# A change to a kernel

A Trainium2 kernel in raw Bass. Each change is traced through the code before it is run; then its result is given, and at the end why.

## The inputs

From the reference program:

~~~python
D_MODEL = 1024
BATCH = 1
SEQ = 2048
DEPTH = 2
N_A_LAYERS = DEPTH // 2
N_B_LAYERS = DEPTH - N_A_LAYERS
ALPHA = (2.0 * DEPTH) ** 0.25
BETA = (8.0 * DEPTH) ** -0.25
LN_EPS = 1e-5
A_HEADS = 4
A_DQK = D_MODEL // 8
A_DV = D_MODEL // 4
A_CHUNK = 64
A_PROJ = 2 * A_HEADS * A_DQK + 2 * A_HEADS * A_DV + 2 * A_HEADS
A_NORM_EPS = 1e-6
B_WINDOWS = (128, 512, 2048)
B_DILATIONS = (1, 4, 16)
B_GROUPS = 3
B_HEADS = 8
B_HEAD_DIM = 64
B_WIDTH = B_HEADS * B_HEAD_DIM
ROPE_THETA = 10000.0
MOE_GROUPS = 4
MOE_EXPERTS_PER_GROUP = 8
MOE_EXPERTS = MOE_GROUPS * MOE_EXPERTS_PER_GROUP
MOE_TOPK = 2
MOE_HIDDEN = D_MODEL // 4
MOE_BLOCK = 128
kernel_name = "yoco_mlstm_dilated_hmoe_deepnorm_adaln"
_drawn_inputs = setup_inputs
def setup_inputs(seed: int = 0) -> dict:
    key = jax.random.key(seed)
    ks = jax.random.split(key, 24)
    f32 = jnp.float32
    d = D_MODEL
    nrm = lambda k, shp: jax.random.normal(k, shp, f32)
    x = nrm(ks[0], (BATCH, SEQ, d))
    c = nrm(ks[1], (BATCH, d))
    offs = jax.random.randint(ks[2], (BATCH, 1), 0, 1024, dtype=jnp.int32)
    positions = (offs + jnp.arange(SEQ, dtype=jnp.int32)[None, :]).astype(jnp.int32)
    ada_w = nrm(ks[3], (DEPTH, d, 6 * d)) * (0.1 * d ** -0.5)
    ada_b = nrm(ks[4], (DEPTH, 6 * d)) * 0.01
    ln_g = 1.0 + 0.02 * nrm(ks[5], (DEPTH, 2, d))
    ln_b = 0.02 * nrm(ks[6], (DEPTH, 2, d))
    a_w_in = nrm(ks[7], (N_A_LAYERS, d, A_PROJ)) * d ** -0.5
    i_bias = 0.1 * nrm(ks[8], (N_A_LAYERS, A_HEADS))
    f_bias = jnp.linspace(3.0, 6.0, A_HEADS, dtype=f32)[None, :] + 0.1 * nrm(ks[9], (N_A_LAYERS, A_HEADS))
    a_b_gate = jnp.concatenate([i_bias, f_bias], axis=-1)
    a_norm_g = 1.0 + 0.02 * nrm(ks[10], (N_A_LAYERS, A_HEADS * A_DV))
    a_w_out = nrm(ks[11], (N_A_LAYERS, A_HEADS * A_DV, d)) * ((A_HEADS * A_DV) ** -0.5 * BETA)
    b_w_kv = nrm(ks[12], (d, 2 * B_GROUPS * B_WIDTH)) * d ** -0.5
    b_w_q = nrm(ks[13], (N_B_LAYERS, d, B_GROUPS * B_WIDTH)) * d ** -0.5
    b_w_o = nrm(ks[14], (N_B_LAYERS, B_WIDTH, d)) * (B_WIDTH ** -0.5 * BETA)
    moe_w_r1 = nrm(ks[15], (DEPTH, d, MOE_GROUPS)) * d ** -0.5
    moe_b_r1 = 0.01 * nrm(ks[16], (DEPTH, MOE_GROUPS))
    moe_w_r2 = nrm(ks[17], (DEPTH, d, MOE_EXPERTS)) * d ** -0.5
    moe_b_r2 = 0.01 * nrm(ks[18], (DEPTH, MOE_EXPERTS))
    moe_w_gate = nrm(ks[19], (DEPTH, MOE_EXPERTS, d, MOE_HIDDEN)) * d ** -0.5
    moe_w_up = nrm(ks[20], (DEPTH, MOE_EXPERTS, d, MOE_HIDDEN)) * d ** -0.5
    moe_w_down = nrm(ks[21], (DEPTH, MOE_EXPERTS, MOE_HIDDEN, d)) * (MOE_HIDDEN ** -0.5 * BETA)
    return {"x": x, "c": c, "positions": positions, "ada_w": ada_w, "ada_b": ada_b,
            "ln_g": ln_g, "ln_b": ln_b, "a_w_in": a_w_in, "a_b_gate": a_b_gate, "a_norm_g": a_norm_g,
            "a_w_out": a_w_out, "b_w_kv": b_w_kv, "b_w_q": b_w_q, "b_w_o": b_w_o,
            "moe_w_r1": moe_w_r1, "moe_b_r1": moe_b_r1, "moe_w_r2": moe_w_r2, "moe_b_r2": moe_b_r2,
            "moe_w_gate": moe_w_gate, "moe_w_up": moe_w_up, "moe_w_down": moe_w_down}
def setup_inputs(seed=0):
    import zlib
    import numpy as np
    out = dict(_drawn_inputs(seed))
    spreads = {}
    factors = {'ada_b': 3.64, 'a_norm_g': 18.5, 'moe_b_r1': 8.0, 'moe_b_r2': 6.613}
    for name, (base, spread) in spreads.items():
        noise = np.random.default_rng([zlib.crc32(name.encode()), seed]).standard_normal(out[name].shape)
        drawn = base * np.exp(spread * noise) if base else spread * noise
        out[name] = __import__('jax').numpy.asarray(drawn.astype(out[name].dtype))
    for name, factor in factors.items():
        out[name] = (out[name] * factor).astype(out[name].dtype)
    return out
~~~

## The kernel

This version passes the check below. Parts that the changes do not touch are left out, as marked.

~~~python
from contextlib import ExitStack
import numpy as np
import concourse.bass as bass
from concourse import mybir
F32 = mybir.dt.float32
F32R = mybir.dt.float32r
I32 = mybir.dt.int32
U32 = mybir.dt.uint32
ALU = mybir.AluOpType
ACT = mybir.ActivationFunctionType
AX_X = mybir.AxisListType.X
ds = bass.ds
P = 128
D = 1024
S = 2048
DEPTH = 2
NT = S // P
KD = D // P
ALPHA = (2.0 * DEPTH) ** 0.25
LN_EPS = 1e-5
AH, DQK, DV = 4, D // 8, D // 4
# ... lines 22 to 26 left out
G, BH, DH = 3, 8, 64
BW = BH * DH
# ... lines 29 to 33 left out
NE = MG * ME
# ... lines 35 to 39 left out
CH = 512
# ... lines 41 to 62 left out
def settle(eng, waited):
    eng.sem_inc(waited, 1)
def wait_from(eng, sem, count):
    if not (isinstance(count, int) and count <= 0):
        eng.wait_ge(sem, count)
# ... lines 68 to 71 left out
    def step(i, parity, whole):
        for stage, lead in stages:
            if whole or 0 <= i + lead < NT:
                stage(i + lead, (parity + lead) % 2)
# ... lines 76 to 83 left out
    def __init__(self, nc, name):
        self.nc, self.name, self.stack, self.sems = nc, name, ExitStack(), []
    def sb(self, name, shape, dtype=F32):
        return self.stack.enter_context(self.nc.sbuf_tensor(f"{self.name}_{name}", shape, dtype))
    def ps(self, name, shape, dtype=F32):
        return self.stack.enter_context(self.nc.psum_tensor(f"{self.name}_{name}", shape, dtype))
    def sem(self, name):
        s = self.stack.enter_context(self.nc.semaphore(f"{self.name}_{name}"))
        self.sems.append(s.num)
        return s
# ... lines 94 to 105 left out
class RopeTables:
    def __init__(self, nc, d, ph):
        HH = DH // 2
# ... lines 109 to 115 left out
    def load(self, sp):
        d = self.d
        sp.dma_start(self.pos[:, :], d["positions"].rearrange("b (c p) -> p (b c)", p=P), allow_slow_non_contiguous=True).then_inc(self.p_in, 16)
        sp.dma_start(self.freq[:, :], d["consts"][:, C_FREQ:C_FREQ + DH // 2]).then_inc(self.p_in, 16)
    def finish(self, sp):
        sp.wait_ge(self.cs_ready, 1)
        sp.dma_start(self.d["cs"], self.cs[:, :, :, :].rearrange("p a c e -> p (a c e)")).then_inc(self.cs_stored, 16)
        sp.wait_ge(self.cs_stored, 16)
    def sines(self, act):
        act.wait_ge(self.r_ready, 1)
        self.nc.scalar.activation(self.cs[:, :, :, :], self.turns[:, :, :, :], ACT.Sin).then_inc(self.cs_ready, 1)
    def angles(self, dve):
# ... lines 128 to 146 left out
        dve.drain()
        lim = 3.1415925
# ... lines 149 to 155 stand in the diff
        cond = ph.sb("cond", [P, KD])
        ones = ph.sb("ones", [P, 1])
        w = ph.sb("w", [P, WB, KD, CH])
        b = ph.sb("b", [1, WB, CH])
        part = ph.sb("part", [P, 2, CH])
        row = ph.sb("row", [1, 2, CH])
        acc = [ph.ps(f"acc{j}", [P, CH]) for j in range(2)]
        c_in, cond_ready, part_ready = ph.sem("c_in"), ph.sem("cond_ready"), ph.sem("part_ready")
        w_in = [ph.sem(f"w_in{j}") for j in range(WB)]
# ... lines 165 to 180 stand in the diff
                    sp.dma_start(w[:, j, :, :], w_dram[:, :, ds(n * CH, CH)]).then_inc(w_in[j], 16)
# ... lines 182 to 193 stand in the diff
                    act.dma_start(d["mod"][0:1, ds(n * CH, CH)], row[:, j % 2, :]).then_inc(stored[j % 2], 16)
                chunks(act, step)
                for j in range(2):
                    act.wait_ge(stored[j], 16 * NCH // 2 + 16)
            @block.tensor
            def _(pe):
                pe.wait_ge(cond_ready, 1)
                def step(n, j):
                    pe.wait_ge(w_in[j], (n - j) * (32 // WB) + 32)
                    pe.wait_ge(row_ready, n + (WB - 1))
# ... lines 204 to 206 left out
                    pe.wait_ge(part_ready, n + 2)
                    nc.tensor.matmul(out, ones[:, :], part[:, j % 2, :], start=False, stop=True).then_inc(acc_ready, 1)
                chunks(pe, step)
            @block.vector
            def _(dve):
                for j in range(2):
# ... lines 213 to 219 stand in the diff
                    for k in range(KP, KD):
                        last, out = k == KD - 1, part[:, j % 2, :]
                        if k == KP:
                            ins = nc.vector.tensor_scalar(out, w[:, j, k, :], cond[:, k:k + 1], None, ALU.mult)
                        else:
                            ins = nc.vector.scalar_tensor_tensor(out, w[:, j, k, :], cond[:, k:k + 1], out, ALU.mult, ALU.add)
                        if last:
                            ins.then_inc(part_ready, 1)
                        else:
                            dve.drain()
                    dve.wait_ge(acc_ready, n + 1)
                    dve.wait_ge(stored[j % 2], 8 * (n - j % 2) + 16)
                    nc.vector.tensor_tensor(row[:, j % 2, :], acc[j % 2][0:1, :], b[:, j, :], ALU.add).then_inc(row_ready, 1)
# ... lines 233 to 235 left out
        eng.dma_start(cols[:, j, :], d["mod"][l, kind * D:(kind + 1) * D].rearrange("(p k) -> p k", k=KD)).then_inc(sem, 16)
class FirstWeights:
    WK, NPF = 2, KD // 2
    def __init__(self, nc):
        self.w = nc.sbuf_tensor("first_w", [P, self.NPF, self.WK, CH], F32).__enter__()
        self.w_in = [nc.semaphore(f"first_w_in{n}").__enter__() for n in range(self.NPF)]
    def load(self, sp, w_dram, col0):
        rows = w_dram.rearrange("(p k) n -> p k n", k=KD)
        for n in range(self.NPF):
            sp.dma_start(self.w[:, n, :, :], rows[:, n * self.WK:(n + 1) * self.WK, col0:col0 + CH]).then_inc(self.w_in[n], 16)
    def wait(self, eng, n, first):
        eng.wait_ge(self.w_in[n % self.NPF], 16 * (first + n // self.NPF + 1))
def project_qk(nc, d, fw):
    NM = S // MACRO
    NGT = 2 * AH
    WC = 2 * QK + NGT
    RING = AH
    with Phase(nc, "pqk") as ph:
        wst = ph.sb("wst", [P, KD, WC - QK])
        ws = ph.sb("ws", [P, 2, KD, WC], F32R)
        bias = ph.sb("bias", [NGT, 1])
        full = ph.sb("full", [P, KD, MACRO])
        hT = ph.sb("hT", [P, 2, 2, KD, MACRO], F32R)
        out = ph.sb("out", [P, 2 * AH, MACRO])
# ... lines 260 to 265 stand in the diff
        WK = 2
        NP = KD // WK
        wk_in = [ph.sem(f"wk_in{g}") for g in range(NP)]
        h_in, hi_ready, lo_ready = ph.sem("h_in"), ph.sem("hi_ready"), ph.sem("lo_ready")
        w_dram = d["a_w_in"][0].rearrange("(p k) n -> p k n", k=KD)
        def macros(eng, step):
# ... lines 272 to 276 left out
        with nc.Block() as block:
            @block.sync
            def _(sp):
                for g, k in enumerate(range(0, KD, WK)):
# ... lines 281 to 286 stand in the diff
                    tok = ds(m * MACRO, MACRO)
                    sp.wait_ge(q_ev, AH * m + AH)
                    settle(sp, waited)
                    sp.dma_start(d["qkT"][0:AH, :, tok].rearrange("h p t -> p h t"), out[:, 0:AH, :]).then_inc(st_q, 16)
                    sp.wait_ge(k_ev, AH * m + AH)
                    settle(sp, waited)
                    sp.dma_start(d["qkT"][AH:2 * AH, :, tok].rearrange("h p t -> p h t"), out[:, AH:2 * AH, :]).then_inc(st_k, 16)
                    sp.wait_ge(g_ev, m + 1)
# ... lines 295 to 300 stand in the diff
            def _(pe):
                def product(out_bank, cols, j, pieces=None):
                    for k in range(KD):
                        if pieces is not None and k % WK == 0:
                            pe.wait_ge(wlo_ready, pieces + k // WK + 1)
# ... lines 306 to 321 left out
            def _(act):
# ... lines 323 to 326 left out
                def load(m):
                    act.dma_start(full[:, :, :], d["hT"][:, :, ds(m * MACRO, MACRO)].rearrange("k p t -> p k t")).then_inc(h_in, 16)
                load(0)
                for g in range(NP):
                    fw.wait(act, g, 4)
                    rows = slice(g * WK, (g + 1) * WK)
                    nc.scalar.activation(ws[:, 0, rows, 0:QK], fw.w[:, g, :, :], ACT.Copy).then_inc(whi_ready, 1)
                rows_hi(0, 0)
                for g in range(NP):
                    act.wait_ge(wk_in[g], 32)
                    rows = slice(g * WK, (g + 1) * WK)
                    nc.scalar.activation(ws[:, 0, rows, QK:WC], wst[:, rows, :], ACT.Copy).then_inc(whi_ready, 1)
                def step(m, j):
                    if not (isinstance(m, int) and m == NM - 1):
                        act.wait_ge(lo_ready, m + 1)
# ... lines 342 to 347 stand in the diff
                            wait_from(act, st_q, 16 * m)
                        nc.scalar.activation(out[:, h, :], mm[h][:, :], ACT.Copy).then_inc(q_ev, 1)
                macros(act, step)
            @block.vector
            def _(dve):
                def weights_lo(cut, before):
                    for g in range(NP):
                        dve.wait_ge(whi_ready, before + g + 1)
                        rows = slice(g * WK, (g + 1) * WK)
                        raw = wst[:, rows, :] if before else fw.w[:, g, :, :]
                        nc.vector.tensor_tensor(ws[:, 1, rows, cut], raw, ws[:, 0, rows, cut], ALU.subtract).then_inc(wlo_ready, 1)
                def rows_lo(m, j):
                    dve.wait_ge(hi_ready, m + 1)
                    nc.vector.tensor_tensor(hT[:, j, 1, :, :], full[:, :, :], hT[:, j, 0, :, :], ALU.subtract).then_inc(lo_ready, 1)
# ... lines 362 to 365 left out
                def step(m, j):
# ... lines 367 to 372 left out
                        nc.vector.tensor_scalar(out[:, AH + h, :], mm[h][:, :], DQK ** -0.5, None, ALU.mult).then_inc(k_ev, 1)
# ... lines 374 to 379 stand in the diff
def gate_rows(nc, d):
    with Phase(nc, "gr") as ph:
# ... lines 382 to 398 left out
        g_in, c_in, out_done = ph.sem("g_in"), ph.sem("c_in"), ph.sem("out_done")
# ... lines 400 to 475 left out
def mlstm(nc, d, mw):
    with Phase(nc, "ml") as ph:
# ... lines 478 to 480 left out
        og = ph.sb("og", [P, 2, D])
# ... lines 482 to 486 left out
        dk = ph.sb("dk", [P, 2, 2, AH])
# ... lines 488 to 494 stand in the diff
        sc = ph.sb("sc", [P, 2, AH, P])
# ... lines 496 to 501 left out
        ht = ph.sb("ht", [P, 2, AH, DV])
# ... lines 503 to 506 left out
        bN = [ph.ps(f"bN{i}", [P, 2, DV]) for i in range(2)]
        bU = [ph.ps(f"bU{i}", [P, 2, DV]) for i in range(2)]
        c_in, k_ready = ph.sem("c_in"), ph.sem("k_ready")
        qk_in = [ph.sem(f"qk_in{j}") for j in range(2)]
        v_in = [ph.sem(f"v_in{j}") for j in range(2)]
        og_in = [ph.sem(f"og_in{j}") for j in range(2)]
# ... lines 513 to 519 stand in the diff
            def _(sp):
                def load_qk(c, j):
                    wait_from(sp, sc_ready, c - 1)
                    settle(sp, waited)
                    tok = ds(c * P, P)
                    sp.dma_start(q[:, j, :, :], d["qkT"][0:AH, :, tok].rearrange("h p t -> p h t")).then_inc(qk_in[j], 16)
                    sp.dma_start(kT[:, j, :, :], d["qkT"][AH:2 * AH, :, tok].rearrange("h p t -> p h t")).then_inc(qk_in[j], 16)
                def load_v(c, j):
                    wait_from(sp, upd_ready, c - 1)
                    settle(sp, waited)
                    sp.dma_start(v[:, j, :, :].rearrange("p h e -> p (h e)"), d["vo"][ds(c * P, P), 0:D]).then_inc(v_in[j], 16)
                def load_og(c, j):
                    wait_from(sp, y_ready, c - 1)
                    settle(sp, waited)
                    sp.dma_start(og[:, j, :], d["vo"][ds(c * P, P), D:2 * D]).then_inc(og_in[j], 16)
                def store(c, j):
                    sp.wait_ge(y_ready, c + 1)
                    settle(sp, waited)
                    sp.dma_start(d["y"][ds(c * P, P), :], y[:, j, :]).then_inc(stored[j], 16)
                sp.dma_start(rowbm[:, :], d["rowbm"]).then_inc(c_in, 16)
                sp.dma_start(colq[:, :, :, :].rearrange("p c q h -> p (c q h)"), d["colq"]).then_inc(c_in, 16)
                sp.dma_start(decay[:, :, :, :].rearrange("p a h c -> p (a h c)"), d["decay"]).then_inc(c_in, 16)
# ... lines 542 to 548 stand in the diff
                skewed(sp, [(load_v, 2), (load_qk, 3), (load_og, 0), (load_later, 0), (store, -2)])
                for j in range(2):
# ... lines 551 to 557 stand in the diff
                    wait_from(pe, iw_ready, c)
                    wait_from(pe, kw_ready, c)
                    pe.wait_ge(qk_in[j], 16 * (c - j) + 32)
                    for h in range(AH):
                        ins = nc.tensor.matmul(bR[:, h, :], sel[:, h, :], rowbm[:, ds(c * P, P)], start=True, stop=True)
# ... lines 563 to 567 left out
                def numerators(c, j):
# ... lines 569 to 572 left out
                    wait_from(pe, ht_ready, c)
# ... lines 574 to 578 left out
                    for h in range(AH):
                        ins = nc.tensor.matmul(bD[:, AH + h:AH + h + 1], kw[:, j, h, :], ones[:, :], start=True, stop=True)
                    ins.then_inc(num_ready, 1)
                    for h in range(AH):
                        ins = nc.tensor.matmul(bU[h // 2][:, h % 2, :], kw[:, j, h, :], v[:, j, h, :], start=True, stop=True)
                    ins.then_inc(upd_ready, 1)
# ... lines 585 to 591 stand in the diff
                    wait_from(act, sc_ready, c)
                    for h in range(AH):
# ... lines 594 to 602 left out
                def root(c, j):
                    act.wait_ge(v_ready, c + 1)
# ... lines 605 to 611 stand in the diff
                skewed(act, [(weights, 1), (own_weights, 1), (divide, 0), (root, -1)])
            @block.vector
            def _(dve):
                nc.vector.memset(C[:, :, :], 0.0)
# ... lines 616 to 622 stand in the diff
                        ins = nc.vector.scalar_tensor_tensor(C[:, h, :], C[:, h, :], dk[:, j, 1, h:h + 1], bU[h // 2][:, h % 2, :], ALU.mult, ALU.add)
                    ins.then_inc(state_ready, 1)
                def columns(c, j):
                    wait_from(dve, state_ready, c - 1)
                    nc.vector.tensor_copy(cq[:, j, :, :], colq[:, ds(c, 1), :, :])
# ... lines 628 to 657 left out
                def normalise(c, j):
# ... lines 659 to 661 left out
                    for h in range(AH):
                        ins = nc.vector.tensor_scalar(ht[:, j, h, :], ht[:, j, h, :], mv[:, j, h, 0:1], std[:, j, 2, h:h + 1], ALU.subtract, ALU.mult)
# ... lines 664 to 680 stand in the diff
        for stage, lead in stages:
            if 0 <= i + lead < NT:
                stage(i + lead, (i + lead) % 2)
class MixerWeights:
    def __init__(self, nc, stack, l):
        self.l, self.K = l, KD if l == 0 else BW // P
        self.w = stack.enter_context(nc.sbuf_tensor(f"mw{l}_w", [P, self.K, D], F32))
# ... lines 688 to 698 stand in the diff
        pool.wait_ge(self.gain_in, 16)
        nc.gpsimd.tensor_scalar(self.gain[:, :], self.gain[:, :], 1.0, None, ALU.add)
        pool.drain()
        for n, (rows, cut) in enumerate(self.pieces):
            pool.wait_ge(self.w_in[n], 16)
            part = self.w[:, rows, cut]
            nc.gpsimd.tensor_tensor(part, part, self.gain[:, cut].rearrange("p (o n) -> p o n", o=1).to_broadcast([P, 2, CH]), ALU.mult).then_inc(self.wg_ready, 1)
def after_mixer(nc, d, l, mw):
    K = KD if l == 0 else BW // P
    W = K * P
    TB = 4
    with Phase(nc, f"am{l}") as ph:
        w, gain, w_in, gain_in, wg_ready, pieces = mw.w, mw.gain, mw.w_in, mw.gain_in, mw.wg_ready, mw.pieces
        ws = ph.sb("ws", [P, 2, K, D], F32R)
        wr = ph.sb("wr", [P, KD, NR])
        br = ph.sb("br", [1, NR])
        ones = ph.sb("ones", [1, P])
# ... lines 716 to 728 left out
        if l:
# ... lines 730 to 734 left out
            og = ph.sb("og", [P, 2, BW])
# ... lines 736 to 738 left out
        acc = [[ph.ps(f"acc{j}{i}", [P, CH]) for i in range(2)] for j in range(2)]
# ... lines 740 to 745 left out
        y_ready, e_in, e_ready, coef_ready, og2_ready, o_used = (ph.sem(s) for s in ("y_ready", "e_in", "e_ready", "coef_ready", "og2_ready", "o_used"))
# ... lines 747 to 752 left out
        with nc.Block() as block:
# ... lines 754 to 838 left out
            def _(act):
# ... lines 840 to 844 left out
                act.dma_start(norm[:, 0, :], d["ln_g"][l, 0:1, :].to_broadcast([P, D])).then_inc(norm_in, 16)
                act.dma_start(norm[:, 1, :], d["ln_b"][l, 0:1, :].to_broadcast([P, D])).then_inc(norm_in, 16)
                def weights_hi(some):
                    for n in some:
                        rows, cut = pieces[n]
# ... lines 850 to 857 stand in the diff
                def branch_weights(c, j):
                    if c % TB == 0:
                        act.wait_ge(e_in, c // TB + 1)
                        part = coef[:, c // TB % 2, :, :, :]
                        nc.scalar.activation(part, part, ACT.Exp).then_inc(e_ready, 1)
                def third_branch(c, j):
                    q, r = c // TB, c % TB
                    act.wait_ge(coef_ready, q + 1)
                    if c >= 2:
                        act.wait_ge(y_ready, c - 1)
                    for h in range(BH):
                        ins = nc.scalar.activation(og2[:, j, h * DH:(h + 1) * DH], o[:, q % 2, r, 2, h * (DH + 2):h * (DH + 2) + DH], ACT.Copy,
                                                   scale=coef[:, q % 2, r, 2, h:h + 1])
# ... lines 871 to 894 left out
            def _(dve):
                v = nc.vector
                v.memset(ones[:, :], 1.0).then_inc(ones_ready, 1)
# ... lines 898 to 900 left out
                def weights_lo(some):
# ... lines 902 to 908 stand in the diff
                def branch_maxima(c, j):
# ... lines 910 to 921 left out
                def branch_coefs(c, j):
# ... lines 923 to 926 left out
                    part = coef[:, q % 2, :, :, :]
# ... lines 928 to 1006 left out
        before = ph.sb("before", [P, P])
        ones = ph.sb("ones", [P, P])
        tokf = ph.sb("tokf", [P, NT])
        rows = ph.sb("rows", [P, P])
# ... lines 1011 to 1045 left out
        rank, total = ph.ps("rank", [P, NT, NE]), ph.ps("total", [P, NT, NE])
# ... lines 1047 to 1068 left out
            def _(act):
                act.wait_ge(e_in, 1)
                nc.scalar.activation(eg[:, :, :], eg[:, :, :], ACT.Exp).then_inc(e_out, 1)
                act.wait_ge(d_in, 1)
                nc.scalar.activation(ex[:, :], dif[:, :], ACT.Exp).then_inc(d_out, 1)
            @block.tensor
            def _(pe):
                pe.wait_ge(both_ready, 1)
                nc.tensor.matmul(rank[:, :, :], before[:, :], both[:, :, :], start=True, stop=True)
                nc.tensor.matmul(total[:, :, :], ones[:, :], both[:, :, :], start=True, stop=True).then_inc(rank_ready, 1)
                for n in range(2 * NT):
                    pe.wait_ge(hot_ready, n + 1)
                    ins = nc.tensor.matmul(slot[:, :, :], ohr[:, n, :], ohb[:, n, :, :], start=(n == 0), stop=(n == 2 * NT - 1))
                ins.then_inc(slot_acc, 1)
# ... lines 1083 to 1181 left out
def experts(nc, d, l):
    JH = HID // P
    with Phase(nc, f"ex{l}") as ph:
# ... lines 1185 to 1193 left out
        WB = 4
# ... lines 1195 to 1204 left out
        acc = [ph.ps(f"acc{i}", [P, CH]) for i in range(2)]
# ... lines 1206 to 1209 left out
        w_in = ph.sem("w_in")
        gu_in = [ph.sem(f"gu_in{j}") for j in range(WB)]
        wd_in, stored = ([ph.sem(f"{n}{j}") for j in range(2)] for n in ("wd_in", "stored"))
        whi_ready, wlo_ready = ph.sem("whi_ready"), ph.sem("wlo_ready")
        x_in = d["pool_dma"](f"ex{l}")
        views = [d[n][l].rearrange("e (p k) n -> e p k n", p=P) for n in ("moe_w_gate", "moe_w_up", "moe_w_down")]
        with nc.Block() as block:
# ... lines 1217 to 1246 left out
                def step(b, j):
                    if not (isinstance(b, int) and b < 2):
                        pool.wait_ge(htp_ready, b - 1)
                    nc.gpsimd.tensor_copy(tokb[:, j:j + 1], tok[:, ds(b, 1)])
                    pool.drain()
                    nc.gpsimd.indirect_dma_start(out=xg[:, j, :], out_offset=None, in_=d["x1"],
                                                 in_offset=bass.IndirectOffsetOnAxis(ap=tokb[:, j:j + 1], axis=0)).then_inc(x_in[j], 16)
# ... lines 1254 to 1334 left out
                def store(b, j):
                    act.wait_ge(y_dve, b + 2)
                    settle(act, waited)
                    act.dma_start(d["ybuf"][ds(b * P, P), :], y[:, j, :]).then_inc(stored[j], 16)
# ... lines 1339 to 1359 left out
            def _(dve):
# ... lines 1361 to 1371 left out
                def output(b, j):
# ... lines 1373 to 1375 left out
                    for half in range(2):
                        cut = slice(half * CH, (half + 1) * CH)
# ... lines 1378 to 1401 left out
                with dve.Fori(0, (NB - 3) // 2) as i:
                    for j in range(2):
                        step(i * 2 + j + 1, (j + 1) % 2, False, False)
                step(NB - 2, 1, False, False)
# ... lines 1406 to 1411 stand in the diff
        self.nc, self.d, CW = nc, d, self.CW
        self.c, self.cond, self.ones = ph.sb("m_c", [P, KD]), ph.sb("m_cond", [P, KD]), ph.sb("m_ones", [P, 1])
        self.w, self.b = ph.sb("m_w", [P, 2, KD, CW]), ph.sb("m_b", [1, 6 * D])
        self.part, self.row = ph.sb("m_part", [P, 2, CW]), ph.sb("m_row", [1, 2, CW])
        self.acc = ph.ps("m_acc", [P, CW])
        self.m_in, self.m_cond_ready, self.part_ready, self.row_ready, self.acc_ready, self.m_waited = (
            ph.sem(s) for s in ("m_in", "m_cond_ready", "m_part_ready", "m_row_ready", "m_acc_ready", "m_waited"))
        self.w_in, self.row_st = ([ph.sem(f"m_{n}{j}") for j in range(2)] for n in ("w_in", "row_st"))
    def sync_start(self, sp):
        sp.dma_start(self.c[:, :], self.d["c"].rearrange("b (p k) -> (b p) k", k=KD)).then_inc(self.m_in, 16)
        sp.dma_start(self.b[:, :], self.d["ada_b"][1:2, :]).then_inc(self.m_in, 16)
    def sync_stages(self, sp):
        CW, w_dram = self.CW, self.d["ada_w"][1].rearrange("(p k) n -> p k n", k=KD)
        def load(c, j):
            wait_from(sp, self.part_ready, c - 1)
            settle(sp, self.m_waited)
            sp.dma_start(self.w[:, j, :, :], w_dram[:, :, ds(c * CW, CW)]).then_inc(self.w_in[j], 16)
        def store(c, j):
            sp.wait_ge(self.row_ready, c + 1)
            settle(sp, self.m_waited)
            sp.dma_start(self.d["mod"][1:2, ds(c * CW, CW)], self.row[:, j, :]).then_inc(self.row_st[j], 16)
        return [(load, 2), (store, -1)]
    def sync_end(self, sp):
        for j in range(2):
            sp.wait_ge(self.row_st[j], 16 * NT // 2)
    def scalar_start(self, act):
        act.wait_ge(self.m_in, 32)
        self.nc.scalar.activation(self.cond[:, :], self.c[:, :], ACT.Silu).then_inc(self.m_cond_ready, 1)
    def tensor_stages(self, pe):
        def total(c, j):
            pe.wait_ge(self.part_ready, c + 1)
            wait_from(pe, self.row_ready, c)
            self.nc.tensor.matmul(self.acc[0:1, :], self.ones[:, :], self.part[:, j, :], start=True, stop=True).then_inc(self.acc_ready, 1)
        return [(total, 0)]
    def vector_start(self, dve):
        self.nc.vector.memset(self.ones[:, :], 1.0)
        dve.drain()
        dve.wait_ge(self.m_cond_ready, 1)
    def vector_stages(self, dve):
# ... lines 1451 to 1460 left out
        def add_bias(c, j):
            dve.wait_ge(self.acc_ready, c + 1)
            wait_from(dve, self.row_st[j], 8 * (c - j))
            v.tensor_tensor(self.row[:, j, :], self.acc[0:1, :], self.b[:, ds(c * self.CW, self.CW)], ALU.add).then_inc(self.row_ready, 1)
        return [(add_bias, -1), (partial, 0)]
class Combine:
    def __init__(self, nc, d, l, ph, lead=0, x2_used=None):
# ... lines 1468 to 1476 left out
        self.cb_in, self.ysum_ready, self.y_used, self.v_ready, self.std_ready, self.x2_ready, self.waited = (
            ph.sem(s) for s in ("cb_in", "ysum_ready", "y_used", "v_ready", "std_ready", "x2_ready", "cb_waited"))
        self.x1_in, self.stored = ([ph.sem(f"{n}{j}") for j in range(2)] for n in ("x1_in", "stored"))
        self.y_in = d["pool_dma"](f"cb{l}")
    def sync_start(self, sp):
        d, l = self.d, self.l
        sp.dma_start(self.dest[:, :, :].rearrange("p c j -> p (c j)"), d["dest"]).then_inc(self.cb_in, 16)
        sp.dma_start(self.norm[:, 0, :], d["ln_g"][l, 1:2, :].to_broadcast([P, D])).then_inc(self.cb_in, 16)
        sp.dma_start(self.norm[:, 1, :], d["ln_b"][l, 1:2, :].to_broadcast([P, D])).then_inc(self.cb_in, 16)
    def sync_stages(self, sp):
        def load(c, j):
            wait_from(sp, self.x2_ready, c - 1)
            settle(sp, self.waited)
            sp.dma_start(self.x1[:, j, :], self.d["x1"][ds(c * P, P), :]).then_inc(self.x1_in[j], 16)
        def store(c, j):
            sp.wait_ge(self.x2_ready, c + 1)
            settle(sp, self.waited)
            sp.dma_start(self.out[ds(c * P, P), :], self.x2[:, j, :]).then_inc(self.stored[j], 16)
        return [(load, self.lead + 2), (store, self.lead - 1)]
    def sync_end(self, sp):
        for j in range(2):
            sp.wait_ge(self.stored[j], 16 * NT // 2)
# ... lines 1499 to 1516 left out
    def vector_start(self, dve):
        dve.wait_ge(self.cb_in, 48)
# ... lines 1519 to 1547 left out
def combine(nc, d, l):
    RB = 4
# ... lines 1550 to 1562 left out
        x1_in, stored = [ph.sem(f"x1_in{j}") for j in range(RB)], [ph.sem(f"stored{j}") for j in range(2)]
# ... lines 1564 to 1568 left out
                def load(c, j):
                    if c >= RB:
                        sp.wait_ge(z_ready, c - RB + 1)
                    sp.dma_start(x1[:, c % RB, :], d["x1"][c * P:(c + 1) * P, :]).then_inc(x1_in[c % RB], 16)
# ... lines 1573 to 1576 left out
                def store(c, j):
                    sp.wait_ge(x2_ready, c + 1)
                    sp.dma_start(d["out"][0][c * P:(c + 1) * P, :], x2[:, j, :]).then_inc(stored[j], 16)
# ... lines 1580 to 1609 left out
                def total(c, j):
                    dve.wait_ge(y_in[c % RB], 32 * (c // RB) + 32)
                    v.tensor_tensor(z[:, j, :], y[:, c % RB, 0, :], y[:, c % RB, 1, :], ALU.add).then_inc(y_used, 1)
                    dve.drain()
                    dve.wait_ge(x1_in[c % RB], 16 * (c // RB) + 16)
                    v.scalar_tensor_tensor(z[:, j, :], x1[:, c % RB, :], ALPHA, z[:, j, :], ALU.mult, ALU.add).then_inc(z_ready, 1)
# ... lines 1616 to 1627 left out
def project(nc, d, which, fw):
    first_layer = which == "vo"
    turned_in = which in ("v", "q")
    fused, roped_out, modulated = which == "k", which in ("k", "q"), which in ("vo", "q")
    HH = DH // 2
    NBK = 2 * AH * DV // CH if first_layer else G
    WC = NBK * CH
    with Phase(nc, f"p{which}") as ph:
        ws = ph.sb("ws", [P, 2, KD, WC], F32R)
        WK = 2
# ... lines 1638 to 1641 left out
        (c_in, cols_ready, whi_ready, wlo_ready, tp_ready, full_ready, hi_ready, lo_ready, mm_ready, ev, roped_ready, rt_ready, rT_ready, csb_ready, waited) = (
            ph.sem(s) for s in ("c_in", "cols_ready", "whi_ready", "wlo_ready", "tp_ready", "full_ready", "hi_ready", "lo_ready", "mm_ready", "ev",
                                "roped_ready", "rt_ready", "rT_ready", "csb_ready", "waited"))
# ... lines 1645 to 1649 left out
        if roped_out:
            cs = ph.sb("cs", [P, 2, NT, HH])
            csb = ph.sb("csb", [P, 2, HH])
            part = ph.sb("part", [P, 4, G, BH, HH])
            roped = ph.sb("roped", [P, G, BH, 2, HH])
            rT = ph.sb("rT", [P, G, 4, P])
            rt = [ph.ps(f"rt{i}", [P, 4, P]) for i in range(G)]
        else:
# ... lines 1658 to 1664 stand in the diff
        w_dram = w_dram if which in ("k", "v") else w_dram[0]
        out_dram = {"vo": "vo", "k": "kT", "v": "v", "q": "qT"}[which]
        full_st, ones_ready = ph.sem("full_st"), ph.sem("ones_ready")
        w_rows = w_dram.rearrange("(p k) n -> p k n", k=KD)
# ... lines 1669 to 1677 left out
        with nc.Block() as block:
            @block.sync
            def _(sp):
# ... lines 1681 to 1689 left out
                def load(c, j):
                    wait_from(sp, (full_ready if modulated else lo_ready) if turned_in else tp_ready, c - 1)
                    settle(sp, waited)
                    if turned_in:
                        sp.dma_start(xT(j), d["x2T"][:, :, ds(c * P, P)].rearrange("k p t -> p k t")).then_inc(x_in[j], 16)
                    else:
                        sp.dma_start(x[:, j, :], x_dram[ds(c * P, P), :]).then_inc(x_in[j], 16)
                def store(c, j):
                    sp.wait_ge(ev, NBK * c + NBK)
                    settle(sp, waited)
                    sp.dma_start(d[out_dram][ds(c * P, P), :], vo[:, j, :, :].rearrange("p g n -> p (g n)")).then_inc(st[j], 16)
# ... lines 1701 to 1900 left out
def attention(nc, d, mw):
    NBLK = S // P
    PER = NBLK // 2
# ... lines 1904 to 1954 left out
        (c_in, s_ready, m_ready, p_ready, t_ready, pT_act, pT_dve, pv_ready, o_ready) = (
            ph.sem(s) for s in ("c_in", "s_ready", "m_ready", "p_ready", "t_ready", "pT_act", "pT_dve", "pv_ready", "o_ready"))
        in_sem, stored = ([ph.sem(f"{n}{j}") for j in range(2)] for n in ("in", "stored"))
# ... lines 1958 to 1971 left out
                def store(hpi):
                    g, hp, par = hpi // HP, hpi % HP, hpi % 2
                    sp.wait_ge(o_ready, PER * (hpi + 1))
                    src = o[:, par, :, :, :].rearrange("p j h e -> p j (h e)")
                    for s_, t_ in zip(split(src, g), by_block(d["o"][g][:, hp * OW:(hp + 1) * OW], g)):
                        sp.dma_start(t_, s_).then_inc(stored[par], 16)
# ... lines 1978 to 1987 left out
            def _(pool):
                mw.fold_gate(nc, pool)
# ... lines 1990 to 2144 left out
~~~

## The check

Each version is built for the chip and then run in the instruction-level simulator with its race detector on. The run must end, and the outputs must be finite and agree with the reference within bounds. A version can fail by a data race, a semaphore race, a deadlock, NaN or inf, wrong values, a read of memory that it has not written, or a refusal by the build. The simulator fills memory that was never written with NaN and refuses most reads of bytes that still belong to an earlier tile.

## Change 1, to the kernel above

~~~diff
--- before.py
+++ after.py
@@ -149,7 +149,7 @@
         v.tensor_scalar(turns[:, :, :, :], rem[:, :, :, :], lim, -lim, ALU.min, ALU.max)
         dve.drain().then_inc(self.r_ready, 1)
 def modulation(nc, d, fw):
-    NCH = 6 * D // CH
+    NCH = 2 * D // CH
     WB, KP = 4, KD // 2
     with Phase(nc, "mod") as ph:
         c_sb = ph.sb("c", [P, KD])
@@ -165,16 +165,13 @@
         acc_ready, row_ready = ph.sem("acc_ready"), ph.sem("row_ready")
         stored, waited = [ph.sem(f"stored{j}") for j in range(2)], ph.sem("waited")
         w_dram = d["ada_w"][0].rearrange("(p k) n -> p k n", k=KD)
-        tables = RopeTables(nc, d, ph)
         def chunks(eng, step):
-            with eng.Fori(0, NCH // WB) as i:
-                for j in range(WB):
-                    step(i * WB + j, j)
+            for n in range(NCH):
+                step(n, n % WB)
         with nc.Block() as block:
             @block.sync
             def _(sp):
                 sp.dma_start(c_sb[:, :], d["c"].rearrange("b (p k) -> (b p) k", k=KD)).then_inc(c_in, 16)
-                tables.load(sp)
                 sp.sem_inc(row_ready, WB)
                 def step(n, j):
                     sp.wait_ge(row_ready, n + 1)
@@ -182,12 +179,10 @@
                     sp.dma_start(b[:, j, :], d["ada_b"][0:1, ds(n * CH, CH)]).then_inc(w_in[j], 16)
                 chunks(sp, step)
                 fw.load(sp, d["a_w_in"][0], 2 * QK)
-                tables.finish(sp)
             @block.scalar
             def _(act):
                 act.wait_ge(c_in, 16)
                 nc.scalar.activation(cond[:, :], c_sb[:, :], ACT.Silu).then_inc(cond_ready, 1)
-                tables.sines(act)
                 def step(n, j):
                     act.wait_ge(row_ready, n + (WB + 1))
                     settle(act, waited)
@@ -213,7 +208,6 @@
                     dve.sem_inc(stored[j], 16)
                 nc.vector.memset(ones[:, :], 1.0)
                 dve.drain().then_inc(part_ready, 1)
-                tables.angles(dve)
                 dve.wait_ge(cond_ready, 1)
                 def step(n, j):
                     dve.wait_ge(w_in[j], (n - j) * (32 // WB) + 32)
@@ -260,6 +254,7 @@
         gates = ph.sb("gates", [NGT, MACRO])
         mm = [ph.ps(f"mm{i}", [P, MACRO]) for i in range(RING)]
         gt = ph.ps("gt", [P, MACRO])
+        tables = RopeTables(nc, d, ph)
         whi_ready, wlo_ready, mm_ready, q_ev, k_ev, g_ev, g_done = (
             ph.sem(s) for s in ("whi_ready", "wlo_ready", "mm_ready", "q_ev", "k_ev", "g_ev", "g_done"))
         b_in, st_q, st_k, st_g, waited = (ph.sem(s) for s in ("b_in", "st_q", "st_k", "st_g", "waited"))
@@ -281,6 +276,7 @@
                     sp.dma_start(wst[:, k:k + WK, 0:QK], w_dram[:, k:k + WK, QK:2 * QK]).then_inc(wk_in[g], 16)
                     sp.dma_start(wst[:, k:k + WK, QK:WC - QK], w_dram[:, k:k + WK, A_PROJ - NGT:A_PROJ]).then_inc(wk_in[g], 16)
                 sp.dma_start(bias[:, :], d["a_b_gate"][0].rearrange("(h o) -> h o", o=1)).then_inc(b_in, 16)
+                tables.load(sp)
                 sp.wait_ge(wlo_ready, NP)
                 fw.load(sp, d["b_w_kv"], 0)
                 def store(m, j):
@@ -295,6 +291,7 @@
                     settle(sp, waited)
                     sp.dma_start(d["gates"].rearrange("g h t -> (g h) t")[:, tok], gates[:, :]).then_inc(st_g, 16)
                 macros(sp, store)
+                tables.finish(sp)
                 for s in (st_q, st_k, st_g):
                     sp.wait_ge(s, 16 * NM)
             @block.tensor
@@ -342,6 +339,8 @@
                         settle(act, waited)
                         load(m + 1)
                         rows_hi(m + 1, 1 - j)
+                    else:
+                        tables.sines(act)
                     for h in range(AH):
                         act.wait_ge(mm_ready, 2 * AH * m + h + 1)
                         if h == 0:
@@ -374,6 +373,8 @@
                     dve.wait_ge(g_done, m + 1)
                     wait_from(dve, st_g, 16 * m)
                     nc.vector.tensor_scalar(gates[:, :], gt[0:NGT, :], bias[:, 0:1], None, ALU.add).then_inc(g_ev, 1)
+                    if isinstance(m, int) and m == 0:
+                        tables.angles(dve)
                 macros(dve, step)
 QU, QEM, QWS = range(3)
 NQT = 3
@@ -488,7 +489,6 @@
         sel = ph.sb("sel", [AH, AH, P])
         ident = ph.sb("ident", [P, P])
         causal = ph.sb("causal", [P, P])
-        ng = ph.sb("ng", [P, D])
         ones = ph.sb("ones", [P, 1])
         dw = ph.sb("dw", [P, AH, P])
         iwb = ph.sb("iwb", [P, AH, P])
@@ -513,7 +513,7 @@
         stored = [ph.sem(f"stored{j}") for j in range(2)]
         scores_ready, dwin_ready, dw_ready, iw_ready, kw_ready = (ph.sem(x) for x in ("scores_ready", "dwin_ready", "dw_ready", "iw_ready", "kw_ready"))
         sc_ready, num_ready, upd_ready, state_ready = (ph.sem(x) for x in ("sc_ready", "num_ready", "upd_ready", "state_ready"))
-        rden_ready, ht_ready, hn_ready, ng_done, y_ready, waited = (ph.sem(x) for x in ("rden_ready", "ht_ready", "hn_ready", "ng_done", "y_ready", "waited"))
+        rden_ready, ht_ready, hn_ready, y_ready, waited = (ph.sem(x) for x in ("rden_ready", "ht_ready", "hn_ready", "y_ready", "waited"))
         cq_ready, v_ready, std_ready = ph.sem("cq_ready"), ph.sem("v_ready"), ph.sem("std_ready")
         with nc.Block() as block:
             @block.sync
@@ -542,7 +542,6 @@
                 sp.dma_start(sel[:, :, :], d["consts"][0:AH, C_SEL:C_SEL + AH * P].rearrange("k (h p) -> k h p", h=AH)).then_inc(c_in, 16)
                 sp.dma_start(ident[:, :], d["consts"][:, C_ID:C_ID + P]).then_inc(c_in, 16)
                 sp.dma_start(causal[:, :], d["consts"][:, C_CAUSAL:C_CAUSAL + P]).then_inc(c_in, 16)
-                sp.dma_start(ng[:, :], d["a_norm_g"][0:1, :].to_broadcast([P, D])).then_inc(c_in, 16)
                 def load_later(c, j):
                     if isinstance(c, int) and c == 0:
                         mw.load(sp, d)
@@ -551,7 +550,7 @@
                     sp.wait_ge(stored[j], 16 * NT // 2)
             @block.tensor
             def _(pe):
-                pe.wait_ge(c_in, 16 * 7)
+                pe.wait_ge(c_in, 16 * 6)
                 pe.wait_ge(k_ready, 1)
                 def scores(c, j):
                     wait_from(pe, sc_ready, c)
@@ -585,7 +584,7 @@
                 skewed(pe, [(scores, 1), (numerators, 0)])
             @block.scalar
             def _(act):
-                act.wait_ge(c_in, 16 * 7)
+                act.wait_ge(c_in, 16 * 6)
                 def weights(c, j):
                     act.wait_ge(cq_ready, c + 1)
                     act.wait_ge(scores_ready, c + 1)
@@ -605,7 +604,7 @@
                     nc.scalar.activation(std[:, j, 1, :], std[:, j, 0, :], ACT.Sqrt).then_inc(std_ready, 1)
                 def divide(c, j):
                     act.wait_ge(rden_ready, c + 1)
-                    wait_from(act, ng_done, c - 1)
+                    wait_from(act, y_ready, c - 1)
                     for h in range(AH):
                         ins = nc.scalar.activation(ht[:, j, h, :], bN[h // 2][:, h % 2, :], ACT.Copy, scale=rden[:, j, h:h + 1])
                     ins.then_inc(ht_ready, 1)
@@ -616,7 +615,7 @@
                 nc.vector.memset(n[:, :], 0.0)
                 nc.vector.memset(ones[:, :], 1.0)
                 dve.drain().then_inc(k_ready, 1)
-                dve.wait_ge(c_in, 16 * 7)
+                dve.wait_ge(c_in, 16 * 6)
                 def state(c, j):
                     dve.wait_ge(upd_ready, c + 1)
                     for h in range(AH):
@@ -664,17 +663,10 @@
                     ins.then_inc(hn_ready, 1)
                 def gate(c, j):
                     dve.wait_ge(og_in[j], 8 * (c - j) + 16)
-                    dve.wait_ge(ng_done, c + 1)
-                    nc.vector.tensor_tensor(y[:, j, :], y[:, j, :], og[:, j, :], ALU.mult).then_inc(y_ready, 1)
+                    wait_from(dve, stored[j], 8 * (c - j))
+                    dve.wait_ge(hn_ready, c + 1)
+                    nc.vector.tensor_tensor(y[:, j, :], ht[:, j, :, :].rearrange("p h e -> p (h e)"), og[:, j, :], ALU.mult).then_inc(y_ready, 1)
                 skewed(dve, [(statistics, -1), (own_logs, 1), (gate, -2), (weigh, 1), (denominators, 0), (state, 0), (columns, 2), (normalise, -1)])
-            @block.gpsimd
-            def _(pool):
-                pool.wait_ge(c_in, 16 * 7)
-                def norm_gain(c, j):
-                    pool.wait_ge(hn_ready, c + 1)
-                    wait_from(pool, stored[j], 8 * (c - j))
-                    nc.gpsimd.tensor_tensor(y[:, j, :], ht[:, j, :, :].rearrange("p h e -> p (h e)"), ng[:, :], ALU.mult).then_inc(ng_done, 1)
-                skewed(pool, [(norm_gain, -1)])
 def straight(eng, stages):
     most, least = max(lead for _, lead in stages), min(lead for _, lead in stages)
     for i in range(-most, NT - least):
@@ -688,11 +680,16 @@
         self.gain = stack.enter_context(nc.sbuf_tensor(f"mw{l}_gain", [P, D], F32))
         self.pieces = [(slice(k, k + 2), slice(half * CH, (half + 1) * CH)) for half in range(2) for k in range(0, self.K, 2)]
         self.w_in = [stack.enter_context(nc.semaphore(f"mw{l}_w_in{n}")) for n in range(len(self.pieces))]
+        if l == 0:
+            self.ng = stack.enter_context(nc.sbuf_tensor("mw0_ng", [P, self.K], F32))
+            self.ng_in = stack.enter_context(nc.semaphore("mw0_ng_in"))
         self.gain_in = stack.enter_context(nc.semaphore(f"mw{l}_gain_in"))
         self.wg_ready = stack.enter_context(nc.semaphore(f"mw{l}_wg_ready"))
     def load(self, sp, d):
         w_dram = (d["a_w_out"] if self.l == 0 else d["b_w_o"])[0].rearrange("(p k) n -> p k n", k=self.K)
         sp.dma_start(self.gain[:, :], d["mod"][self.l:self.l + 1, 2 * D:3 * D].to_broadcast([P, D])).then_inc(self.gain_in, 16)
+        if self.l == 0:
+            sp.dma_start(self.ng[:, :], d["a_norm_g"][0].rearrange("(p k) -> p k", k=self.K)).then_inc(self.ng_in, 16)
         for n, (rows, cut) in enumerate(self.pieces):
             sp.dma_start(self.w[:, rows, cut], w_dram[:, rows, cut]).then_inc(self.w_in[n], 16)
     def fold_gate(self, nc, pool):
@@ -850,8 +847,11 @@
                         if l:
                             act.wait_ge(wg_ready, n + 1)
                         else:
+                            act.wait_ge(mw.ng_in, 16)
                             act.wait_ge(w_in[n], 16)
-                        nc.scalar.activation(ws[:, 0, rows, cut], w[:, rows, cut], ACT.Copy).then_inc(whi_ready, 1)
+                            nc.scalar.activation(ws[:, 0, rows.start, cut], w[:, rows.start, cut], ACT.Copy, scale=mw.ng[:, rows.start:rows.start + 1])
+                            rows = slice(rows.start + 1, rows.stop)
+                        nc.scalar.activation(ws[:, 0, rows, cut], w[:, rows, cut], ACT.Copy, scale=1.0 if l else mw.ng[:, rows]).then_inc(whi_ready, 1)
                 def rest_of_weights(c, j):
                     if c == 0 and l == 0:
                         weights_hi(range(HALF, 2 * HALF))
@@ -902,7 +902,12 @@
                     for n in some:
                         rows, cut = pieces[n]
                         dve.wait_ge(whi_ready, n + 1)
-                        v.tensor_tensor(ws[:, 1, rows, cut], w[:, rows, cut], ws[:, 0, rows, cut], ALU.subtract).then_inc(wlo_ready, 1)
+                        if l:
+                            v.tensor_tensor(ws[:, 1, rows, cut], w[:, rows, cut], ws[:, 0, rows, cut], ALU.subtract).then_inc(wlo_ready, 1)
+                        else:
+                            for k in range(rows.start, rows.stop):
+                                ins = v.scalar_tensor_tensor(ws[:, 1, k, cut], w[:, k, cut], mw.ng[:, k:k + 1], ws[:, 0, k, cut], ALU.mult, ALU.subtract)
+                            ins.then_inc(wlo_ready, 1)
                 def rest_of_weights(c, j):
                     if c == 0 and l == 0:
                         weights_lo(range(HALF, 2 * HALF))
@@ -1406,6 +1411,80 @@
                 step(NB - 1, 0, False, True)
                 turned(NB - 1)
                 output(NB - 1, 0)
+class RestOfModulation:
+    CW, PER = 128, 2
+    def __init__(self, nc, d, ph):
+        self.nc, self.d, CW = nc, d, self.CW
+        assert NT * self.PER * CW == 4 * D
+        self.c, self.cond, self.ones = ph.sb("r_c", [P, KD]), ph.sb("r_cond", [P, KD]), ph.sb("r_ones", [P, 1])
+        self.w, self.b = ph.sb("r_w", [P, 2, KD, CW]), ph.sb("r_b", [1, 2, 2, CW])
+        self.part, self.row = ph.sb("r_part", [P, 2, CW]), ph.sb("r_row", [1, 2, CW])
+        self.acc = ph.ps("r_acc", [P, CW])
+        self.r_in, self.r_cond_ready, self.ones_ready, self.part_ready, self.row_ready, self.acc_ready, self.r_waited = (
+            ph.sem(s) for s in ("r_in", "r_cond_ready", "r_ones_ready", "r_part_ready", "r_row_ready", "r_acc_ready", "r_waited"))
+        self.w_in, self.row_st = ([ph.sem(f"r_{n}{s}") for s in range(2)] for n in ("w_in", "row_st"))
+    def cut(self, n):
+        return ds(n * self.CW + 2 * D, self.CW)
+    def sync_start(self, sp):
+        sp.dma_start(self.c[:, :], self.d["c"].rearrange("b (p k) -> (b p) k", k=KD)).then_inc(self.r_in, 16)
+    def sync_stages(self, sp):
+        w_dram = self.d["ada_w"][0].rearrange("(p k) n -> p k n", k=KD)
+        def load(c, j):
+            for s in range(2):
+                n = c * 2 + s
+                wait_from(sp, self.part_ready, n - 1)
+                settle(sp, self.r_waited)
+                if s == 0:
+                    wait_from(sp, self.row_ready, n - 2)
+                    settle(sp, self.r_waited)
+                sp.dma_start(self.w[:, s, :, :], w_dram[:, :, self.cut(n)]).then_inc(self.w_in[s], 16)
+                sp.dma_start(self.b[:, j, s, :], self.d["ada_b"][0:1, self.cut(n)]).then_inc(self.w_in[s], 16)
+        def store(c, j):
+            for s in range(2):
+                n = c * 2 + s
+                sp.wait_ge(self.row_ready, n + 1)
+                settle(sp, self.r_waited)
+                sp.dma_start(self.d["mod"][0:1, self.cut(n)], self.row[:, s, :]).then_inc(self.row_st[s], 16)
+        return [(load, 0), (store, -1)]
+    def sync_end(self, sp):
+        for s in range(2):
+            sp.wait_ge(self.row_st[s], 16 * NT)
+    def scalar_start(self, act):
+        act.wait_ge(self.r_in, 16)
+        self.nc.scalar.activation(self.cond[:, :], self.c[:, :], ACT.Silu).then_inc(self.r_cond_ready, 1)
+    def tensor_stages(self, pe):
+        def total(c, j):
+            if isinstance(c, int) and c == 0:
+                pe.wait_ge(self.ones_ready, 1)
+            for s in range(2):
+                n = c * 2 + s
+                pe.wait_ge(self.part_ready, n + 1)
+                wait_from(pe, self.row_ready, n)
+                self.nc.tensor.matmul(self.acc[0:1, :], self.ones[:, :], self.part[:, s, :], start=True, stop=True).then_inc(self.acc_ready, 1)
+        return [(total, -1)]
+    def vector_start(self, dve):
+        self.nc.vector.memset(self.ones[:, :], 1.0).then_inc(self.ones_ready, 1)
+        dve.wait_ge(self.r_cond_ready, 1)
+    def vector_stages(self, dve):
+        v = self.nc.vector
+        def partial(c, j):
+            for s in range(2):
+                n = c * 2 + s
+                dve.wait_ge(self.w_in[s], 32 * c + 32)
+                wait_from(dve, self.acc_ready, n - 1)
+                out = self.part[:, s, :]
+                v.tensor_scalar(out, self.w[:, s, 0, :], self.cond[:, 0:1], None, ALU.mult)
+                for k in range(1, KD):
+                    dve.drain()
+                    ins = v.scalar_tensor_tensor(out, self.w[:, s, k, :], self.cond[:, k:k + 1], out, ALU.mult, ALU.add)
+                ins.then_inc(self.part_ready, 1)
+        def add_bias(c, j):
+            for s in range(2):
+                n = c * 2 + s
+                dve.wait_ge(self.acc_ready, n + 1)
+                wait_from(dve, self.row_st[s], 16 * c)
+                v.tensor_tensor(self.row[:, s, :], self.acc[0:1, :], self.b[:, j, s, :], ALU.add).then_inc(self.row_ready, 1)
+        return [(partial, 0), (add_bias, -1)]
 class LaterModulation:
     CW = 6 * D // NT
     def __init__(self, nc, d, ph):
@@ -1658,7 +1737,7 @@
             VC = CH if first_layer else BH * VW
             vo = ph.sb("vo", [P, 2, NBK, VC])
         cb = Combine(nc, d, 0, ph, lead=3, x2_used=tp_ready) if fused else None
-        lm = LaterModulation(nc, d, ph) if which == "v" else None
+        lm = LaterModulation(nc, d, ph) if which == "v" else RestOfModulation(nc, d, ph) if first_layer else None
         x = cb.x2 if fused else ph.sb("x", [P, 2, D])
         x_dram = d["x"][0] if first_layer else d.get("x2")
         w_dram, col0 = {"vo": (d.get("a_w_in"), 2 * QK), "k": (d.get("b_w_kv"), 0), "v": (d.get("b_w_kv"), QW), "q": (d.get("b_w_q"), 0)}[which]
~~~

### Trace

1. Hunks in order.
 - `modulation`: `NCH` 12 to 4, `chunks` unrolled, `RopeTables` removed with its load, sines, angles and finish.
 - `project_qk`: `RopeTables` allocated there; load and finish on sync, `sines` on scalar in the last macro step, `angles` on vector after macro 0.
 - `mlstm`: `ng`, its DMA, `ng_done` and the gpsimd block go; `c_in` 112 to 96; `divide` waits on `y_ready`; `gate` reads `ht`.
 - `MixerWeights`: `ng` [P, K] and `ng_in` for layer 0.
 - `after_mixer`: layer 0 hi and lo weights scaled by `mw.ng`.
 - `RestOfModulation`: new buffers, one PSUM tile `r_acc`, new semaphores.
 - `project`: `lm` becomes `RestOfModulation` for "vo".

2. `modulation` counts. Does the shorter loop still meet its waits? `row_ready` starts at 4 by `sp.sem_inc(row_ready, WB)`. Chunks 0 to 3 use slots 0 to 3. `w_in[j]` must reach (n - j) * 8 + 32 = 32, which two DMAs give. PE waits 3, 4, 5, 6; chunk 2 needs row 0 and chunk 3 needs row 1, each produced by vector without needing the later chunk. Stores wait 5 to 8. The vector waits on `stored` are 16, 16, 32, 32, and the final wait is 16 * 4 // 2 + 16 = 48: the initial 16 plus two stores. It closes. Columns 0 to 2047 of `mod` are written here, kinds 0 and 1.

3. `RopeTables` in `project_qk`. Who orders `sines` after `angles`? `act.wait_ge(self.r_ready, 1)` against the drain with `r_ready`. `finish` waits on `cs_ready` and then on `cs_stored`. The vector call is guarded by `isinstance(m, int) and m == 0`, so it needs macro 0 peeled; the body of `macros` is left out. `wait_from(dve, st_g, 16 * m)` is useful only for an integer zero, which suits a peeled first step, but it does not prove one. The value of `MACRO` and the table sizes are also left out, so the space total cannot be formed. If macro 0 is an integer, vector step 0 needs nothing from the last scalar step, so no cycle arises there.

4. `mlstm`. The constant DMAs left are `rowbm`, `colq`, `decay`, `sel`, `ident`, `causal`: six, 96, matching `16 * 6`. Can `divide(c)` overwrite `ht` slot j while `gate(c-2)` reads it? `wait_from(act, y_ready, c - 1)` needs gates 0 to c-2. On vector, `gate` at lead -2 stands in step c before `denominators` at lead 0, so `gate(c-2)` does not sit behind work that needs `divide(c)`. `gate` waits for `hn_ready` c+1, the semaphore on the last normalise instruction, which supplies the same-engine wait the Trainium skill asks for on VectorE. The y slot is protected by `wait_from(dve, stored[j], 8 * (c - j))`: for c = 2, j = 0 it is 16, the first store. These close.

5. Folded gain. `w` rows are `"(p k) n -> p k n"`, and `ng` is `"(p k) -> p k"`, so partition p, index k names the same feature in both. The scalar engine waits for `ng_in` 16 before use. For rows 0 and 1 the first activation takes column 0, and the second takes slice(1, 2), a [P, 1] scale. Vector waits on `whi_ready`, carried by the second activation on the in-order scalar queue, then subtracts per k. The lo part is w * ng minus hi, the intended remainder. It closes.

6. `RestOfModulation` ranges. c = 0 to 15, n = 2c + s = 0 to 31; `cut` starts at 2048 for n = 0 and ends at 6144 for n = 31. Each `w_in[s]` gains 32 per c, matching `32 * c + 32`. `row_st[s]` gains 16 per c; the end wait is 16 * 16. `r_b` slot j is reloaded after `row_ready` n - 2: for c = 2 that is 2, rows 0 and 1 done. These close. The added buffers are about 12 KiB and one bank; the rest of `project` is left out, so no sum can be formed.

7. Order on vector. `vector_stages` returns `[(partial, 0), (add_bias, -1)]`, and the printed drivers call `for stage, lead in stages:` in list order. Step 0: `partial(0)` writes n = 0 and 1; the waits on `acc_ready` are -1 and 0, skipped. `part_ready` reaches 2. Step 1: `partial(1)` comes before `add_bias(0)`.
 - s = 0, n = 2: `wait_from(dve, self.acc_ready, n - 1)` needs 1. PE `total(0)` with n = 0 has `part_ready` >= 1 and no row wait, so it issues and gives `acc_ready` 1.
 - s = 1, n = 3: the wait needs `acc_ready` 2, so the total of n = 1 must have finished.

8. Can the total of n = 1 run? PE executes `wait_from(pe, self.row_ready, n)` with n = 1, because the single bank `r_acc` must be emptied of total 0. `row_ready` 1 comes only from `add_bias` for n = 0. That instruction is in `add_bias(0)`, lead -1, step 1 on vector, behind `partial(1)`. Vector is stopped inside `partial(1)` at n = 3. So vector waits for PE, and PE waits for vector.

9. Could another increment break the cycle? `r_acc_ready` is incremented only by the matmul in `total`, `r_row_ready` only by the add in `add_bias`; both are new semaphores. Sync `load(1)` waits for `part_ready` 1 and 2, already met, and `store(0)` waits for `row_ready` itself. No other engine supplies row 0. `LaterModulation` lists `(add_bias, -1)` before `(partial, 0)`, and with that order the cycle would not form; here the pair is the other way round. The lines of `project` that splice the stages into its list are left out; the cycle holds wherever the two keep their returned order.

10. A middle trip, c = 5: `partial(5)` at n = 11 needs `acc_ready` 10, so total 9, which needs `row_ready` 9, so `add_bias` for n = 8, in `add_bias(4)` after `partial(5)`. The fault is structural, but the first stop is at c = 1.

11. Weighing. The waits of steps 2, 4 and 5 close on the printed lines. The peeled macro 0 and the space in `project_qk` and `project` rest on unseen lines and give no finding. The cycle between `partial(1)` and `total(0)` is certain on every schedule with the returned stage order, since it depends only on program order on two engines. The forecast is a deadlock in the "vo" projection at the second vector step.

Verdict before the run: it deadlocks (chance of passing: 6 in 100).

### Result

The version deadlocked.

~~~text
DeadlockException: Deadlock detected!
simulate(): machine quiescent with 11 timeline(s) still parked — deadlock:
  Core 0: DVE waits for PE, PE waits for DVE.
  The program has branches, so an instruction said to be still to come may never run.
  Core 0: DVE is stuck at I-1913 (TensorScalarPtr, kernel.py:1476): pvo_r_acc_ready (Sem150) is 1 and must be >= 2. PE I-858 (Matmult, kernel.py:1463) would add 1, but PE is stuck at it; 14 more instructions would add to it.
  Core 0: PE is stuck at I-858 (Matmult, kernel.py:1463): pvo_r_row_ready (Sem149) is 0 and must be >= 1. DVE I-1929 (TensorTensor, kernel.py:1486) would add 1, but comes 15 instructions after I-1913, where DVE is stuck; 15 more instructions would add to it.
  Core 0: SP is stuck at I-276 (EventSemaphore, just before kernel.py:1447): pvo_r_row_ready (Sem149) is 0 and must be >= 1. DVE I-1929 (TensorTensor, kernel.py:1486) would add 1, but comes 15 instructions after I-1913, where DVE is stuck; 15 more instructions would add to it.
  Core 0: ACT is stuck at I-1715 (RegisterAlu, just before kernel.py:1870): pvo_tp_ready (Sem130) is 3 and must be >= 4. PE I-895 (Matmult, kernel.py:1829) would add 1, but comes 34 instructions after I-858, where PE is stuck; 4 more instructions would add to it.
  Core 0: PL is stuck at I-2264 (TensorTe
~~~

## Trying a fix

Steps 7 and 8 found it: DVE I-1913 is partial(1) at n = 3, wanting pvo_r_acc_ready 2; PE I-858 is total 1, wanting pvo_r_row_ready 1, which DVE I-1929 supplies 15 instructions later. The repair is to put add_bias(c - 1) ahead of partial(c).

~~~diff
--- before.py
+++ after.py
@@ -1485,5 +1485,5 @@
                 wait_from(dve, self.row_st[s], 16 * c)
                 v.tensor_tensor(self.row[:, s, :], self.acc[0:1, :], self.b[:, j, s, :], ALU.add).then_inc(self.row_ready, 1)
-        return [(partial, 0), (add_bias, -1)]
+        return [(add_bias, -1), (partial, 0)]
 class LaterModulation:
     CW = 6 * D // NT
~~~

With the swap, the totals that add_bias(c - 1) needs are those whose partial sums vector wrote one step earlier, and row 2c - 2 is added before total 2c - 1 is awaited. The waits of partial(c) are then already met. No count or buffer changes. The remaining risk is in left-out lines: where project splices the stages, and whether macro 0 in project_qk is an integer, which this deadlock may have hidden. Passing is likely. Chance of passing: 84 in 100.

The patched version passed the check.

The run confirms that the swapped list cures the deadlock in the simulator; the patched version was not run on a chip. A second PSUM tile, with PE waiting for `row_ready` n - 1 in place of n, would be another mend, but the printed lines do not show whether a bank is free. "The waits of partial(c) are then already met" is false: `dve.wait_ge(self.w_in[s], 32 * c + 32)` can still be open; only those on `acc_ready` are met.

## Why change 1 failed

The deciding rule comes from the code and is confirmed by the message: each engine meets its waits in program order, so a wait must not stand ahead of the work on which its own count depends. Before the change these chunks ran in `modulation`, whose `acc` has two PSUM tiles, and no `RestOfModulation` existed. A chip would be harmed: the Trainium skill's page on debugging hangs lists unsatisfiable semaphore waits as a cause of a hang (not run).

The trace in hindsight. The forecast was right. Step 8 decided it, after step 7 had set n = 3 against the count of 2. Recounted: step 2's final wait is 48, step 4's y wait at c = 2 is 16, step 6's new buffers come to 12,356 bytes, and step 10 chains total 9 to row 8 in `add_bias(4)`. Step 3 rested on the left-out body of `macros`, and steps 6 and 9 on left-out lines of `project`. The message settles step 9's doubt: the stages keep their returned order. The patched version also settles, for the simulator, the peeled macro 0.

To carry over. When two sub-chunks share one PSUM tile and a stage waits on the second one's matmul, check that the emptying of the first does not come after that wait in the same engine's program order.
